# A change to a kernel

A Trainium2 kernel in Tile. Each change is traced through the code before it is run; then its result is given, and at the end why.

## The inputs

From the reference program:

~~~python
D_MODEL = 1024
BATCH = 1
SEQ = 256
DEPTH = 2
D_FF = 2816
NORM_EPS = 1e-6
FFN_RES_WEIGHT = 0.5
GM_WIDTH = 512
GM_GROUPS = 4
GM_CHUNK = 128
RET_HEADS = 4
RET_DK = 64
RET_DV = 128
RET_CHUNK = 128
NSA_HEADS = 8
NSA_KV = 2
NSA_REP = NSA_HEADS // NSA_KV
NSA_DH = 64
CMP_LEN = 32
CMP_STRIDE = 16
CMP_HIDDEN = 128
SLC_BLOCK = 64
N_SELECT = 16
WINDOW = 512
Q_BLOCK = 128
N_NSA_BRANCH = 3
N_MIXERS = 3
MIX_WIDTH = 512
IN_SPLITS = (GM_WIDTH, GM_WIDTH, RET_HEADS * RET_DK, RET_HEADS * RET_DK, RET_HEADS * RET_DV, RET_HEADS * RET_DV, NSA_HEADS * NSA_DH, 6 * NSA_KV * NSA_DH, N_NSA_BRANCH * NSA_HEADS)
D_IN = sum(IN_SPLITS)
BIG = 1e9
NEG = -1e30
kernel_name = 'hybrid_gmlp_retention_nsa_macaron'
_first_inputs = setup_inputs
_narrow_inputs = setup_inputs
~~~

The reference program's inputs, by name, type and shape:

~~~text
x: float32 [1, 256, 1024]
ffn1_norm: float32 [2, 1024]
ffn1_w1: float32 [2, 1024, 5632]
ffn1_w2: float32 [2, 2816, 1024]
mix_norm: float32 [2, 1024]
w_in: float32 [2, 1024, 3864]
gm_ln_g: float32 [2, 512]
gm_ln_b: float32 [2, 512]
gm_ws: float32 [2, 4, 128, 128]
gm_bs: float32 [2, 4, 128]
ret_gn_g: float32 [2, 512]
ret_gn_b: float32 [2, 512]
cmp_pos: float32 [2, 2, 32, 64]
cmp_w1: float32 [2, 2, 2048, 128]
cmp_w2: float32 [2, 2, 128, 64]
w_branch_out: float32 [2, 3, 512, 1024]
w_merge_gate: float32 [2, 1024, 3072]
b_merge_gate: float32 [2, 3072]
w_o: float32 [2, 1024, 1024]
ffn2_norm: float32 [2, 1024]
ffn2_w1: float32 [2, 1024, 5632]
ffn2_w2: float32 [2, 2816, 1024]
final_norm: float32 [1024]
~~~

## The kernel

This version passes the check below.

~~~python
from contextlib import ExitStack
import concourse.bass as bass
import concourse.tile as tile
from concourse import mybir
from concourse._compat import with_exitstack
F32 = mybir.dt.float32
F32R = mybir.dt.float32r
AF = mybir.ActivationFunctionType
ALU = mybir.AluOpType
AX = mybir.AxisListType
L = 2
D = 1024
T = 256
FF = 2816
NJ = FF // 128
EPS = 1e-6
NEG = -1e30
GC = 0.7978845608028654
GS = 0.21145921592590802
W2_SPLIT = (8, 8, 6)
SLOT = 1024
AHEAD = 2
FFN_SPLIT = 7
MIX_SPLIT = 5
HID = (2, 4, 5, 7)
WIDE = 7
W1_WIDE = 1
W1_WIDE_END = 22
WARM = 12
WAIT_NORM = 3.0
WAIT_POW = 1.0
WAIT_FIRST = 16.0
WAIT_FOLD = 3.0
WAIT_CMP = 7.0
WAIT_COPY = 0.5
WAIT_SCORE = 4.5
WAIT_PT = 3.5
WAIT_CB = 8.0
WAIT_GN = 3.5
WAIT_LN = 6.0
WAIT_GMLP = 10.0
def _pieces():
    w1 = [(8, 128)] * (2 * NJ)
    w2 = [(k, 128) for k in W2_SPLIT] * 8
    win = [(8, 128)] * 4 + [(3, 280), (3, 280), (2, 280)] + [(8, 128)] * 12 + [(4, 256)] * 8 + [(8, 128)] * 8
    merge = [(8, 128)] * (24 + 8 + 4)
    return (w1 + w2 + win + merge + [(8, 128)] * 8 + w1 + w2) * L
@with_exitstack
def tile_hybrid_block(
    ctx: ExitStack,
    tc: tile.TileContext,
    w: bass.AP,
    x: bass.AP,
    norms: bass.AP,
    gn: bass.AP,
    bmg: bass.AP,
    lnp: bass.AP,
    bs: bass.AP,
    wst: bass.AP,
    cw2: bass.AP,
    cpos: bass.AP,
    c_sq: bass.AP,
    c_alibi: bass.AP,
    c_decay: bass.AP,
    c_cmp: bass.AP,
    c_vm: bass.AP,
    out: bass.AP,
):
    nc = tc.nc
    PSUM = bass.MemoryType.PSUM
    const = ctx.enter_context(tc.tile_pool(name="const", bufs=1))
    ring = ctx.enter_context(tc.tile_pool(name="ring", bufs=1))
    act = ctx.enter_context(tc.tile_pool(name="act", bufs=1))
    ps = ctx.enter_context(tc.tile_pool(name="ps", bufs=1, space=PSUM))
    ctx.enter_context(tc.manual_schedule(engines={mybir.EngineType.PE}))
    uid = [0]
    def nm(s):
        uid[0] += 1
        return f"{s}_{uid[0]}"
    def ctile(shape, src, eng, name, bufs=1):
        t = const.tile(shape, F32, tag=name, name=nm(name), bufs=bufs)
        eng.dma_start(t, src)
        return t
    def s8(dt=F32R):
        return act.tile([128, 2, 4, 256], dt, tag="s8", name=nm("s8"), bufs=6)
    def flat8(dt=F32):
        t = s8(dt)
        return [t[:, i].rearrange("p a b -> p (a b)") for i in range(2)]
    def x16():
        return act.tile([128, 2, 8, 256], F32R, tag="xhl", name=nm("xhl"), bufs=2)
    def t2(tag="t2", bufs=6):
        return act.tile([128, 512], F32, tag=tag, name=nm(tag), bufs=bufs)
    def small(n, tag="small", bufs=22):
        return act.tile([128, n], F32, tag=tag, name=nm(tag), bufs=bufs)
    def pmm():
        return ps.tile([128, 512], F32, tag="mm", name=nm("mm"), bufs=2)
    def psc():
        return ps.tile([128, 512], F32, tag="sc", name=nm("sc"), bufs=3)
    def pso():
        return ps.tile([128, 512], F32, tag="o", name=nm("o"), bufs=1)
    def pms():
        return ps.tile([128, 512], F32, tag="ms", name=nm("ms"), bufs=2)
    V = nc.vector
    S = nc.scalar
    G = nc.gpsimd
    clk = [0.0]
    sides = []
    def mm(o, lhsT, rhs, start, stop):
        nc.tensor.matmul(o, lhsT=lhsT, rhs=rhs, start=start, stop=stop)
        n = 1
        for d in rhs.shape[1:]:
            n *= d
        if lhsT.dtype == F32R:
            clk[0] += max(n / 2400.0, 0.107) + 0.0025
        else:
            clk[0] += max(4 * n / 2400.0, 0.214)
    def transpose(o, i):
        nc.tensor.transpose(o, i, ident)
        clk[0] += 0.109
    class Side:
        def __init__(self, gen):
            self.gen, self.wake, self.done = gen, clk[0], False
        def ready(self):
            w_ = self.wake
            return w_() if callable(w_) else clk[0] >= w_
        def step(self):
            try:
                d = next(self.gen)
                self.wake = d if callable(d) else clk[0] + d
            except StopIteration:
                self.done = True
                sides.remove(self)
    def side(gen):
        sd = Side(gen)
        sd.kind = gen.__name__
        sides.append(sd)
        return sd
    def run_sides():
        for sd in list(sides):
            if not sd.done and sd.ready():
                sd.step()
    def finish(cond, *kinds):
        while not cond():
            n = 0
            for sd in list(sides):
                if cond():
                    return
                if not sd.done and (not kinds or sd.kind in kinds) and (not callable(sd.wake) or sd.wake()):
                    sd.step()
                    n += 1
            assert n
    woff = [0]
    specs = _pieces()
    pool_lo = [8]
    queue = []
    def issue(cuts=1, between=None):
        kn, n = specs[len(queue)]
        raw = ring.tile([128, SLOT], F32, tag="raw", name=nm("raw"), bufs=3)
        hl = ring.tile([128, 2, SLOT], F32R, tag="hl", name=nm("hl"), bufs=4)
        hi, lo = hl[:, 0], hl[:, 1]
        o, m = woff[0], kn * n
        woff[0] += 128 * m
        src = w[o:o + 128 * m].rearrange("(p f) -> p f", p=128)
        for c in range(cuts):
            if between:
                between(c)
            s_ = slice(c * m // cuts, (c + 1) * m // cuts)
            nc.sync.dma_start(raw[:, s_], src[:, s_])
            S.copy(hi[:, s_], raw[:, s_])
            cut = m if cuts > 1 else (kn * pool_lo[0] // 8) * n
            for e, a, b in ((V, s_.start, min(cut, s_.stop)), (G, max(cut, s_.start), s_.stop)):
                if a < b:
                    e.tensor_tensor(out=lo[:, a:b], in0=raw[:, a:b], in1=hi[:, a:b].bitcast(F32), op=ALU.subtract)
        w3 = hl[:, :, :m].rearrange("p c (k n) -> p c k n", n=n)
        queue.append([w3[:, :, k] for k in range(kn)])
    used = [0]
    def piece(kn, n, cuts=1, between=None, ahead=AHEAD):
        if between:
            issue(cuts, between)
        i = used[0]
        while len(queue) < len(specs) and len(queue) <= i + ahead:
            issue({1: 4, 2: 2}.get(len(queue), 1))
        used[0] += 1
        assert specs[i] == (kn, n)
        r, queue[i] = queue[i], None
        return r
    def mm_feat(o, wk, ak, first, last):
        n = len(wk)
        for i in range(n):
            wh, wl = wk[i][:, 0], wk[i][:, 1]
            ah, al = ak[i][:, 0], ak[i][:, 1]
            mm(o, lhsT=wh, rhs=ah, start=first and i == 0, stop=False)
            mm(o, lhsT=wh, rhs=al, start=False, stop=False)
            mm(o, lhsT=wl, rhs=ah, start=False, stop=last and i == n - 1)
            yield
    def mm_wide(o, wk, ak, first, last):
        n = len(wk)
        for i in range(n):
            mm(o.rearrange("p (a b) -> p a b", a=2), lhsT=wk[i][:, 0], rhs=ak[i], start=first and i == 0, stop=False)
            mm(o[:, 0:256], lhsT=wk[i][:, 1], rhs=ak[i][:, 0], start=False, stop=last and i == n - 1)
            yield
    def mm_pair(os_, wks, ak):
        n = len(ak)
        for i0, i1 in ((0, n - 2), (n - 2, n)):
            for o, wk in zip(os_, wks):
                yield from mm_feat(o, wk[i0:i1], ak[i0:i1], i0 == 0, i1 == n)
    def mm_tok(o, wk, ak, half, first, last):
        n = len(wk)
        t = slice(half * 128, half * 128 + 128)
        for i in range(n):
            wh, wl = wk[i][:, 0], wk[i][:, 1]
            ah, al = ak[i][:, 0], ak[i][:, 1]
            mm(o, lhsT=ah[:, t], rhs=wh, start=first and i == 0, stop=False)
            mm(o, lhsT=ah[:, t], rhs=wl, start=False, stop=False)
            mm(o, lhsT=al[:, t], rhs=wh, start=False, stop=last and i == n - 1)
            yield
    C = {}
    BF = mybir.dt.bfloat16
    g_norm = const.tile([128, 7, 8], F32, tag="gnorm", name="gnorm")
    nc.scalar.dma_start(g_norm, norms)
    xall = const.tile([128, 8, 256], F32, tag="x", name="x")
    xs = [xall[:, k] for k in range(8)]
    ones = const.tile([128, 128], F32, tag="ones", name="ones")
    G.memset(ones, 1.0)
    mhalf = const.tile([128, 4], F32, tag="mhalf", name="mhalf")
    G.memset(mhalf, -0.5)
    S.activation(mhalf[:, 2:4], mhalf[:, 0:2], AF.Copy)
    def warm(n):
        wp = pso()
        for i in range(n):
            nc.tensor.matmul(wp[:, 0:128], lhsT=ones, rhs=ones, start=True, stop=True)
    warm(WARM)
    def norm_begin(i):
        st = {"i": i, "n": 0, "q": []}
        if i < 6:
            hl = x16()
            st["h"], st["l"] = hl[:, 0], hl[:, 1]
            st["a"] = [hl[:, :, k] for k in range(8)]
        st["acc"] = act.tile([128, 256], F32, tag="acc", name=nm("acc"), bufs=1)
        return st
    def norm_tile(st, k, late=False):
        if st["i"] < 6:
            g = g_norm[:, st["i"], k:k + 1]
            S.activation(st["h"][:, k], xs[k], AF.Copy, scale=g)
            V.scalar_tensor_tensor(st["l"][:, k], xs[k], g, st["h"][:, k].bitcast(F32), op0=ALU.mult, op1=ALU.subtract)
        if late:
            return
        square(st, k)
    def square(st, k):
        last = st["n"] == 7 and st["i"] > 0
        if st["n"] == 0:
            G.tensor_tensor(out=st["acc"], in0=xs[k], in1=xs[k], op=ALU.mult)
        else:
            q = act.tile([128, 256], F32, tag="sq", name=nm("sq"), bufs=2)
            if last and st["i"] < 6:
                S.activation(q, xs[k], AF.Square)
            else:
                (V if last else G).tensor_tensor(out=q, in0=xs[k], in1=xs[k], op=ALU.mult)
            if last and st["i"] == 6:
                st["sq"] = q
            else:
                (V if last else G).tensor_tensor(out=st["acc"], in0=st["acc"], in1=q, op=ALU.add)
        st["n"] += 1
    def norm_col(st):
        p = pms()
        parts = [st["acc"]] + ([st["sq"]] if "sq" in st else [])
        for h in range(2):
            for n, t in enumerate(parts):
                mm(p[:, h:h + 1], lhsT=t[:, h * 128:h * 128 + 128], rhs=ones[:, 0:1], start=n == 0, stop=n == len(parts) - 1)
        c = small(2, "col", 2)
        V.tensor_scalar(c, p[:, 0:2], 1.0 / D, EPS, op0=ALU.mult, op1=ALU.add)
        r = small(2, "rcol", 2)
        G.tensor_tensor(out=r, in0=c, in1=mhalf[:, 0:2], op=ALU.pow)
        return r
    def norm_end(st, d0=WAIT_NORM, d1=WAIT_POW):
        yield d0
        r = norm_col(st)
        yield d1
        q = pms()
        for h in range(2):
            transpose(q[:, h * 128:h * 128 + 128], r[:, h:h + 1].to_broadcast([128, 128]))
        st["r"], st["R"] = r, q[:, 0:256]
        if st["i"] < 6:
            st["R"] = act.tile([128, 256], F32, tag="R", name=nm("R"), bufs=2)
            V.tensor_copy(st["R"], q[:, 0:256])
        for f in st["q"]:
            f()
    def when_scaled(st, f):
        if "R" in st:
            f()
        else:
            st["q"].append(f)
    def scaled(st):
        return lambda: "R" in st
    def x_update(d, p, nst):
        for i in range(0, p.shape[-1], 256):
            V.scalar_tensor_tensor(xs[d], p[:, i:i + 256], 0.5, xs[d], op0=ALU.mult, op1=ALU.add)
        norm_tile(nst, d)
    def ffn(st, nxt, first=False, load=None):
        hs = []
        t4 = []
        def evac(j, p):
            R2 = st["R"][:, None, :].to_broadcast([128, 2, 256])
            if j % 4 == 0:
                t4[:] = [s8()]
            h4, l4 = t4[0][:, 0], t4[0][:, 1]
            t, u = t2(), t2()
            t3 = t.rearrange("p (a b) -> p a b", a=2)
            if isinstance(p, list):
                for n in range(2):
                    S.copy(t3[:, n], p[n][:, 256:512])
                    V.tensor_tensor(out=t3[:, n], in0=p[n][:, 0:256], in1=t3[:, n], op=ALU.add)
                V.tensor_tensor(out=t3, in0=t3, in1=R2, op=ALU.mult)
            elif isinstance(p, tuple):
                for n in range(2):
                    V.tensor_tensor(out=t3[:, n], in0=p[n][:, 0:256], in1=st["R"], op=ALU.mult)
            else:
                V.tensor_tensor(out=t3, in0=p.rearrange("p (a b) -> p a b", a=2), in1=R2, op=ALU.mult)
            S.activation(u[:, 0:256], t[:, 0:256], AF.Silu)
            V.tensor_tensor(out=u[:, 256:512], in0=u[:, 0:256], in1=t[:, 256:512], op=ALU.mult)
            S.copy(h4[:, j % 4], u[:, 256:512])
            V.tensor_tensor(out=l4[:, j % 4], in0=u[:, 256:512], in1=h4[:, j % 4].bitcast(F32), op=ALU.subtract)
            hs.append(t4[0][:, :, j % 4])
        for j in range(NJ):
            if j == 4:
                pool_lo[0] = FFN_SPLIT
                if load is not None:
                    side(loads(load))
            wide = W1_WIDE <= j < W1_WIDE_END if not first else 4 <= j < W1_WIDE_END
            p = [pmm(), psc()] if wide else pmm() if j % 2 == 0 else psc()
            if wide:
                for half in range(2):
                    yield from mm_wide(p[half], piece(8, 128), st["a"], True, True)
                when_scaled(st, lambda j=j, p=p: evac(j, p))
                continue
            if j == 0 and not first:
                wks = [piece(8, 128), piece(8, 128)]
                p = (p, psc())
                yield from mm_pair([p[0][:, 0:256], p[1][:, 0:256]], wks, st["a"])
            for half in range(2):
                if j == 0 and not first:
                    break
                if first and j == 0 and half == 0:
                    def xload(c):
                        nc.sync.dma_start(xall[:, 2 * c:2 * c + 2], x[:, 2 * c:2 * c + 2])
                        for k in (2 * c, 2 * c + 1):
                            norm_tile(st, k, True)
                    wk = piece(8, 128, 4, xload)
                    for k in range(8):
                        square(st, k)
                else:
                    wk = piece(8, 128)
                yield from mm_feat(p[:, half * 256:half * 256 + 256], wk, st["a"], True, True)
            when_scaled(st, lambda j=j, p=p: evac(j, p))
        if len(hs) < NJ:
            finish(scaled(st))
        pool_lo[0] = 8
        nst = norm_begin(nxt)
        for d in range(8):
            p = pmm()
            f, o = (mm_wide, p) if d < WIDE else (mm_feat, p[:, 0:256])
            k = 0
            for n in W2_SPLIT:
                wk = piece(n, 128)
                yield from f(o, wk, hs[k:k + n], k == 0, k + n == NJ)
                k += n
            x_update(d, o, nst)
        side(norm_end(nst))
        return nst
    def gelu2(z, o, n):
        q = t2()[:, :n]
        S.activation(q, z, AF.Square, scale=GS)
        V.scalar_tensor_tensor(q, q, 1.0, z, op0=ALU.add, op1=ALU.mult)
        S.activation(q, q, AF.Tanh, scale=GC)
        V.scalar_tensor_tensor(o, q, 1.0, z, op0=ALU.add, op1=ALU.mult)
    P = {}
    def loads(l):
        yield 0.0
        if l == 0:
            C["alibi"] = const.tile([128, 8, 256], BF, tag="alibi", name="alibi")
            tmp = s8(F32)
            for i in range(2):
                nc.sync.dma_start(tmp[:, i], c_alibi[:, 4 * i:4 * i + 4])
                G.tensor_copy(C["alibi"][:, 4 * i:4 * i + 4], tmp[:, i])
            C["decay"] = ctile([128, 4, 256], c_decay, nc.sync, "decay")
            C["ccmp"] = ctile([128, 2, 2, 4, 2, 16], c_cmp, nc.sync, "ccmp")
            V.tensor_tensor(out=fold, in0=ident[:, 0:30], in1=ident[:, 30:60], op=ALU.add)
            C["vm"] = ctile([128, 8], c_vm, nc.sync, "vm")
        P["lng"] = ctile([128, 2, 512], lnp[l:l + 1].to_broadcast([128, 2, 512]), nc.sync, "lng")
        P["bsb"] = ctile([128, 4, 128], bs[l:l + 1].to_broadcast([128, 4, 128]), nc.sync, "bsb")
        P["wt"] = ctile([128, 4, 128], wst[:, l], nc.sync, "wt")
        for g in range(4):
            G.tensor_tensor(out=P["wt"][:, g], in0=P["wt"][:, g], in1=tri, op=ALU.mult)
        P["w2c"] = ctile([128, 192], cw2[:, l], nc.sync, "w2c")
        P["pos"] = ctile([128, 2, 16], cpos[:, l], nc.sync, "pos")
        P["gnc"] = ctile([128, 2, 4], gn[:, l], nc.sync, "gnc")
        P["bm"] = ctile([128, 24], bmg[:, l], nc.sync, "bm")
        V.tensor_scalar(P["bm"], P["bm"], 0.5, None, op0=ALU.mult)
    def mixer(l, st, nxt):
        a = st["a"]
        lng, bsb, wt, w2c, pos, gnc, bm = (P[k] for k in ("lng", "bsb", "wt", "w2c", "pos", "gnc", "bm"))
        alibi, decay, ccmp, vm = (C[k] for k in ("alibi", "decay", "ccmp", "vm"))
        Xs = [t[:, 0:960].rearrange("p (k c n) -> p k c n", c=2, n=30) for t in flat8(F32R)]
        QT = x16()
        QS = QT[:, 0].rearrange("p (g j) t -> p g j t", g=2)
        tb = s8(F32).rearrange("p i a b -> p (i a) b")
        QZa = tb[:, 0:4].rearrange("p (b v) t -> p b v t", b=2)
        QZ = [QZa[:, b] for b in range(2)]
        kTr = [tb[:, 4], tb[:, 5]]
        vr = [tb[:, 6:8].rearrange("p a b -> p (a b)"), t2("vr2", 1)]
        for z in QZ:
            G.memset(z[0:64, 1], 0.0)
            G.memset(z[64:128, 0], 0.0)
        dd, AT0 = flat8()
        AT1, sg = flat8()
        vls, gus = flat8()
        yns = dd.rearrange("p (i a) -> p i a", i=2)
        dd = dd.rearrange("p (i v t) -> p i v t", i=2, v=2)
        sg = sg.rearrange("p (h t) -> p h t", h=4)
        ATs = [AT0, AT1]
        VZ = [QT[:, 1, 4 * i:4 * i + 4].rearrange("p a b -> p (a b)").rearrange("p (k b c d) -> p k b c d", k=2, b=2, c=4) for i in range(2)]
        for z in VZ:
            G.memset(z.bitcast(F32)[:, :, :, 1:3], 0.0)
        KK = act.tile([128, 2, 2, 528], F32R, tag="ks", name=nm("ks"), bufs=1)
        G.memset(KK.bitcast(F32)[:, :, :, 0:16], 0.0)
        KS = [KK[:, 0], KK[:, 1]]
        HX = act.tile([128, 4, 2, 16], F32, tag="hx", name=nm("hx"), bufs=1)
        G.memset(HX, 0.0)
        VC = t2("vc", 1).rearrange("p (j c) -> p j c", j=4)
        yh, yl, yt, ms = {}, {}, {}, []
        ev = set()
        def new_y(b):
            yt[b] = s8()
            yh[b], yl[b] = yt[b][:, 0], yt[b][:, 1]
        new_y(1)
        def has(*names):
            return lambda: all(n in ev for n in names)
        def mirror(lo, hi):
            yield WAIT_COPY
            f = KK.bitcast(F32)
            nc.sync.dma_start(f[64:128, :, 0, lo:hi], f[0:64, :, 0, lo:hi])
            nc.sync.dma_start(f[0:64, :, 1, lo:hi], f[64:128, :, 1, lo:hi])
            ev.add(f"k{lo}")
        def split_k(src, lo, hi):
            for v in range(2):
                s_ = slice(v * 64, v * 64 + 64)
                S.copy(KS[0][s_, v, lo:hi], src(v)[s_])
                V.tensor_tensor(out=KS[1][s_, v, lo:hi], in0=src(v)[s_], in1=KS[0][s_, v, lo:hi].bitcast(F32), op=ALU.subtract)
            side(mirror(lo, hi))
        cT = t2()
        def compress():
            hid = []
            yield has("cT")
            c3 = cT.rearrange("p (i t) -> p i t", i=2)
            for v in range(2):
                nc.sync.dma_start(dd[0:64, :, v], c3[v * 64:v * 64 + 64])
                nc.sync.dma_start(dd[64:128, :, v, 0:255], c3[v * 64:v * 64 + 64, :, 1:256])
            for i in range(2):
                X = t2()[:, 0:480]
                X4 = X.rearrange("p (k v n) -> p k v n", k=16, v=2)
                for v in range(2):
                    for hf in range(2):
                        V.tensor_tensor(out=X4[:, 8 * hf:8 * hf + 8, v],
                                        in0=dd[:, i, v, 16 * hf:16 * hf + 240].rearrange("p (n s) -> p s n", s=16)[:, 0:16:2],
                                        in1=pos[:, i, 8 * hf:8 * hf + 8, None].to_broadcast([128, 8, 15]), op=ALU.add)
                Xk = X.rearrange("p (k n) -> p k n", n=30)
                S.copy(Xs[i][:, :, 0], Xk)
                V.tensor_tensor(out=Xs[i][:, :, 1], in0=Xk, in1=Xs[i][:, :, 0].bitcast(F32), op=ALU.subtract)
            for i in range(2):
                yield has(f"c1{i}")
                pc = t2()[:, 0:256]
                S.copy(pc[0:60], pcs[i][0:60, 0:256])
                yield WAIT_FOLD
                p = pms()
                for c in range(2):
                    mm(p[:, 0:30], lhsT=pc[0:60, c * 128:c * 128 + 128], rhs=fold[0:60], start=c == 0, stop=c == 1)
                h = small(64, "hid", 2)
                V.tensor_copy(h[:, 0:30], p[:, 0:30])
                gelu2(h[:, 0:30], h[:, 32:62], 30)
                hid.append(h[:, 32:62])
            for v in range(2):
                V.tensor_scalar(HX[:, :, v, 0:15], hid[1][:, None, v * 15:v * 15 + 15].to_broadcast([128, 4, 15]), 0.5, None, op0=ALU.mult)
            yield WAIT_CMP
            p = pms()
            mm(p[:, 0:30], lhsT=w2c[:, 0:128], rhs=hid[0], start=True, stop=True)
            kc = small(32, "hid", 2)
            V.tensor_scalar(kc[:, 0:30], p[:, 0:30], 0.5, None, op0=ALU.mult)
            split_k(lambda v: kc[:, v * 15:v * 15 + 15], 0, 15)
            p = pms()
            mm(p[:, 0:64], lhsT=HX.rearrange("p j g n -> p (j g n)"), rhs=w2c[:, 128:192], start=True, stop=True)
            V.tensor_tensor(out=VC.rearrange("p j (g d) -> p (j g) d", d=64), in0=p[:, None, 0:64].to_broadcast([128, 8, 64]),
                            in1=vm[:, :, None].to_broadcast([128, 8, 64]), op=ALU.mult)
            new_y(0)
            ev.add("cmp")
        pcs = []
        def hidden(n):
            i, hf = n // 2, n % 2
            if hf == 0:
                pcs.append(pms())
            wk = piece(8, 128)
            for k in range(8):
                mm(pcs[i][0:60, 0:256].rearrange("p (c n) -> p c n", c=2), lhsT=Xs[i][:, 8 * hf + k].rearrange("p c n -> p (c n)"), rhs=wk[k],
                   start=hf == 0 and k == 0, stop=hf == 1 and k == 7)
                yield
            if hf:
                ev.add(f"c1{i}")
        gate = []
        os, scs = {}, {}
        def unit(qt, g):
            qs = slice(qt * 128, qt * 128 + 128)
            nk = 128 * (qt + 1)
            if g == 0:
                scs[qt] = act.tile([128, 128], F32, tag="scc", name=nm("scc"), bufs=2)
            sc4 = scs[qt].rearrange("p (j g n) -> p j g n", j=4, g=2)
            Ps = []
            prev = {(0, 1): "t00", (1, 0): "t01", (1, 1): "t10"}.get((qt, g))
            for j in range(4):
                if j == 1 and prev:
                    yield has(prev)
                q_ = QS[:, g, j, qs]
                if qt == 0:
                    p = psc()
                    for i in range(2):
                        mm(p[:, 0:288].rearrange("p (b n) -> p b n", b=2), lhsT=q_, rhs=KS[i][:, g, 0:512].rearrange("p (b n) -> p b n", b=2)[:, :, 0:144],
                           start=i == 0, stop=i == 1)
                    sv = [p[:, 16:144], p[:, 160:288]]
                else:
                    p, p2 = psc(), psc()
                    for i in range(2):
                        mm(p[:, 0:272], lhsT=q_, rhs=KS[i][:, g, 0:272], start=i == 0, stop=i == 1)
                    for i in range(2):
                        mm(p2[:, 0:256], lhsT=q_, rhs=KS[i][:, g, 272:528], start=i == 0, stop=i == 1)
                    sv = [p[:, 16:272], p2[:, 0:256]]
                Pt = act.tile([128, 2, 256], F32, tag="P", name=nm("P"), bufs=5)
                mx = small(2)
                sm = small(2)
                for b in range(2):
                    V.tensor_tensor_reduce(out=Pt[:, b, 0:nk], in0=sv[b], in1=alibi[:, g * 4 + j, 256 - nk:256], scale=1.0,
                                           scalar=-3e38, op0=ALU.add, op1=ALU.max, accum_out=mx[:, b:b + 1])
                V.tensor_tensor(out=sc4[:, j, g], in0=p[:, 0:16], in1=ccmp[:, 0, qt, j, g], op=ALU.add)
                V.tensor_scalar(mx, mx, -1.0, None, op0=ALU.mult)
                for b in range(2):
                    S.activation(Pt[:, b, 0:nk], Pt[:, b, 0:nk], AF.Exp, bias=mx[:, b:b + 1], accum_out=sm[:, b:b + 1])
                cf = small(2)
                V.reciprocal(cf, sm)
                V.tensor_tensor(out=cf, in0=cf, in1=gate[qt][:, g * 4 + j, 1:3], op=ALU.mult)
                V.tensor_scalar(Pt[:, 0, 0:nk], Pt[:, 0, 0:nk], cf[:, 0:1], None, op0=ALU.mult)
                S.activation(Pt[:, 1, 0:nk], Pt[:, 1, 0:nk], AF.Copy, scale=cf[:, 1:2])
                Ps.append(Pt)
                yield WAIT_SCORE
            ev.add(f"s{qt}{g}")
            yield 2.5
            if g == 0:
                if qt == 1:
                    yield has("yc0")
                os[qt] = pso()
            o = os[qt]
            banks = [(b, kb) for b in range(2) for kb in range(qt + 1)]
            PT = {}
            def pv(n):
                b, kb = banks[n]
                ph, pl = PT.pop(n)
                vh, vl_ = (VZ[i][:, kb, b, 2 * g:2 * g + 2].rearrange("p c d -> p (c d)") for i in range(2))
                mm(o, lhsT=vh, rhs=ph, start=g == 0 and n == 0, stop=False)
                mm(o, lhsT=vl_, rhs=ph, start=False, stop=False)
                mm(o, lhsT=vh, rhs=pl, start=False, stop=False)
            for n, (b, kb) in enumerate(banks):
                pt = psc()
                for j in range(4):
                    transpose(pt[:, j * 128:j * 128 + 128], Ps[j][:, b, kb * 128:kb * 128 + 128])
                ph = act.tile([128, 512], F32R, tag="ph", name=nm("ph"), bufs=2)
                pl = act.tile([128, 512], F32R, tag="pl", name=nm("pl"), bufs=1)
                S.copy(ph, pt)
                V.tensor_tensor(out=pl, in0=pt, in1=ph.bitcast(F32), op=ALU.subtract)
                PT[n] = (ph, pl)
                if n == len(banks) - 1:
                    ev.add(f"t{qt}{g}")
                yield WAIT_PT
                pv(n)
            ev.add(f"u{qt}{g}")
        def cmp_branch(qt):
            yield has(f"s{qt}0", f"s{qt}1")
            sc = scs[qt]
            s3 = sc.rearrange("p (h n) -> p h n", n=16)
            mx = small(8)
            V.tensor_reduce(out=mx, in_=s3, axis=AX.X, op=ALU.max)
            V.tensor_tensor(out=s3, in0=s3, in1=mx[:, :, None].to_broadcast([128, 8, 16]), op=ALU.subtract)
            S.activation(sc, sc, AF.Exp)
            yield 2.0
            V.tensor_tensor(out=sc, in0=sc, in1=ccmp[:, 1, qt].rearrange("p j g n -> p (j g n)"), op=ALU.mult)
            sm = small(8)
            V.tensor_reduce(out=sm, in_=s3, axis=AX.X, op=ALU.add)
            V.tensor_scalar(sm, sm, 1e-30, None, op0=ALU.max)
            V.reciprocal(sm, sm)
            V.tensor_tensor(out=sm.rearrange("p (j g) -> p g j", g=2), in0=sm.rearrange("p (j g) -> p g j", g=2),
                            in1=gate[qt][:, :, 0].rearrange("p (g j) -> p g j", g=2), op=ALU.mult)
            V.tensor_tensor(out=s3, in0=s3, in1=sm[:, :, None].to_broadcast([128, 8, 16]), op=ALU.mult)
            yield WAIT_CB
            p = pms()
            transpose(p[:, 0:128], sc)
            ct = act.tile([128, 128], F32, tag="sct", name=nm("sct"), bufs=1)
            S.copy(ct, p[:, 0:128])
            yield 3.0
            yield has(f"u{qt}0", f"u{qt}1", "yalloc")
            o = os[qt]
            for j in range(4):
                mm(o[:, j * 128:j * 128 + 128], lhsT=VC[:, j], rhs=ct, start=False, stop=j == 3)
            qs = slice(qt * 128, qt * 128 + 128)
            o3 = o.rearrange("p (j t) -> p j t", j=4)
            S.copy(yh[2][:, :, qs], o3)
            V.tensor_tensor(out=yl[2][:, :, qs], in0=o3, in1=yh[2][:, :, qs].bitcast(F32), op=ALU.subtract)
            ev.add(f"yc{qt}")
        def attention():
            yield has("cmp", "q", "k0", "k16", "v")
            yield 4.0
            for qt in range(2):
                for g in range(2):
                    side(unit(qt, g))
                    yield has(f"s{qt}{g}")
                side(cmp_branch(qt))
        def retention():
            yield has("qr", "kr")
            yield 2.0
            AT = []
            for b in range(2):
                for jb in range(2):
                    ni = 256 - 128 * jb
                    p = pms()
                    p3 = p[:, 0:2 * ni].rearrange("p (h i) -> p h i", h=2)
                    mm(p3, lhsT=kTr[b][:, jb * 128:jb * 128 + 128], rhs=QZ[b][:, :, jb * 128:256], start=True, stop=True)
                    A3 = ATs[b][:, 512 * jb:512 * jb + 2 * ni].rearrange("p (h i) -> p h i", h=2)
                    V.tensor_tensor(out=A3, in0=p3, in1=decay[:, 2 * b:2 * b + 2, 0:ni], op=ALU.mult)
                    AT.append(A3)
                    yield 2.5
            yield has("vr", "cmp")
            yield 1.5
            for it in range(2):
                o = pms()
                for h in range(4):
                    for jb in range(it + 1):
                        mm(o[:, h * 128:h * 128 + 128], lhsT=AT[2 * (h // 2) + jb][:, h % 2, (it - jb) * 128:(it - jb) * 128 + 128],
                           rhs=vr[jb][:, h * 128:h * 128 + 128], start=jb == 0, stop=jb == it)
                stt = small(24, "bn", 2)
                mv = small(8)
                mv3 = mv.rearrange("p (h c) -> p h c", c=2)
                for h in range(4):
                    V.bn_stats(stt[:, h * 6:h * 6 + 6], o[:, h * 128:h * 128 + 128])
                    V.bn_aggr(mv3[:, h], stt[:, h * 6:h * 6 + 6])
                rs = small(8)
                V.tensor_scalar(rs[:, 0:4], mv3[:, :, 1], EPS, None, op0=ALU.add)
                G.tensor_tensor(out=rs[:, 4:8], in0=rs[:, 0:4], in1=mhalf, op=ALU.pow)
                yn = yns[:, it]
                yield WAIT_GN
                for h in range(4):
                    V.tensor_scalar(yn[:, h * 128:h * 128 + 128], o[:, h * 128:h * 128 + 128], mv3[:, h, 0:1], rs[:, 4 + h:5 + h],
                                    op0=ALU.subtract, op1=ALU.mult)
            yield 7.0
            yield has("sg")
            yield 2.0
            for it in range(2):
                yn = yns[:, it]
                p = pms()
                y = t2()
                ts_ = slice(it * 128, it * 128 + 128)
                for h in range(4):
                    hs = slice(h * 128, h * 128 + 128)
                    transpose(p[:, hs], yn[:, hs])
                for h in range(4):
                    hs = slice(h * 128, h * 128 + 128)
                    S.activation(y[:, hs], p[:, hs], AF.Identity, scale=gnc[:, 0, h:h + 1], bias=gnc[:, 1, h:h + 1])
                y3 = y.rearrange("p (h t) -> p h t", h=4)
                V.tensor_tensor(out=y3, in0=y3, in1=sg[:, :, ts_], op=ALU.mult)
                S.activation(yh[1][:, :, ts_], y3, AF.Copy, scale=0.5)
                V.scalar_tensor_tensor(yl[1][:, :, ts_], y3, 0.5, yh[1][:, :, ts_].bitcast(F32), op0=ALU.mult, op1=ALU.subtract)
            mt = s8(F32)
            ms.extend([mt[:, 0], mt[:, 1]])
            new_y(2)
            ev.update(("yb", "yalloc"))
        u2 = {}
        vl = []
        def gv_evac(c):
            def f(p):
                for h in range(2):
                    S.activation(vls[:, 512 * h + c * 256:512 * h + c * 256 + 256], p[:, h * 256:h * 256 + 256], AF.Copy, scale=st["r"][:, h:h + 1])
                if c:
                    side(gv_norm())
            return f
        def gv_norm():
            yield 0.0
            v2 = [vls[:, 512 * h:512 * h + 512] for h in range(2)]
            for h in range(2):
                gelu2(v2[h], v2[h], 512)
            yield 3.0
            mvs, rss = [], []
            for h in range(2):
                stt = small(6, "bn", 2)
                mv = small(2)
                V.bn_stats(stt, v2[h])
                V.bn_aggr(mv, stt)
                rs = small(2)
                V.tensor_scalar(rs[:, 0:1], mv[:, 1:2], 4 * EPS, None, op0=ALU.add)
                G.tensor_tensor(out=rs[:, 1:2], in0=rs[:, 0:1], in1=mhalf[:, 0:1], op=ALU.pow)
                mvs.append(mv)
                rss.append(rs)
            yield WAIT_LN
            for h in range(2):
                V.tensor_scalar(v2[h], v2[h], mvs[h][:, 0:1], rss[h][:, 1:2], op0=ALU.subtract, op1=ALU.mult)
                G.tensor_tensor(out=v2[h], in0=v2[h], in1=lng[:, 0], op=ALU.mult)
                G.tensor_tensor(out=v2[h], in0=v2[h], in1=lng[:, 1], op=ALU.add)
                vl.append(v2[h])
            ev.add("gv")
        def gmlp(g, z):
            yield lambda: 0 in yh and "gv" in ev
            yield WAIT_GMLP
            q = pms()
            for n in range(2):
                mm(q[:, n * 128:n * 128 + 128], lhsT=vl[n][:, g * 128:g * 128 + 128], rhs=wt[:, g], start=True, stop=True)
            y = t2()
            V.tensor_tensor(out=y[:, 0:256].rearrange("p (n t) -> p n t", n=2), in0=q[:, 0:256].rearrange("p (n t) -> p n t", n=2),
                            in1=bsb[:, g:g + 1].to_broadcast([128, 2, 128]), op=ALU.add)
            V.scalar_tensor_tensor(y[:, 256:512], y[:, 0:256], 0.5, z, op0=ALU.mult, op1=ALU.mult)
            S.copy(yh[0][:, g], y[:, 256:512])
            V.tensor_tensor(out=yl[0][:, g], in0=y[:, 256:512], in1=yh[0][:, g].bitcast(F32), op=ALU.subtract)
            ev.add(f"ya{g}")
        side(compress())
        side(attention())
        side(retention())
        def feat(n, f, pair=False, after=None):
            for j in range(0, n, 2):
                p = pmm()
                if pair:
                    p = (p[:, 0:256], psc()[:, 0:256])
                    wks = [piece(8, 128), piece(8, 128)]
                    yield from mm_pair(p, wks, a)
                    when_scaled(st, lambda p=p: f(0, p))
                    return
                else:
                    for i in range(2):
                        wk = piece(8, 128)
                        yield from mm_feat(p[:, i * 256:i * 256 + 256], wk, a, True, True)
                        if after is not None and after + j + i in HID:
                            yield from hidden(HID.index(after + j + i))
                when_scaled(st, lambda j=j, p=p: f(j, p.rearrange("p (a b) -> p a b", a=2)))
        def R2():
            return st["R"][:, None, :].to_broadcast([128, 2, 256])
        def tok(cuts, n, f):
            if n > 256:
                ps_ = [psc(), pmm()]
                k = 0
                for m in cuts:
                    wk = piece(m, n)
                    for i in range(m):
                        for h in range(2):
                            yield from mm_tok(ps_[h][:, 0:n], wk[i:i + 1], a[k:k + 1], h, k == 0, k == 7)
                        k += 1
                for h in range(2):
                    when_scaled(st, lambda h=h: f(h, ps_[h]))
            else:
                wk = []
                for i, m in enumerate(cuts):
                    wk += piece(m, n, ahead=min(AHEAD, 3 - i))
                p = pmm()
                for h in range(2):
                    yield from mm_tok(p[:, h * n:h * n + n], wk, a, h, True, True)
                when_scaled(st, lambda: f(p))
        def f_c(i, o):
            for n in range(2):
                V.tensor_tensor(out=cT[:, n * 256:n * 256 + 256], in0=o[n], in1=st["R"], op=ALU.mult)
            ev.add("cT")
        def f_qr(j, o):
            for v in range(2):
                s_ = slice(v * 64, v * 64 + 64)
                V.tensor_tensor(out=QZa[s_, :, v], in0=o[s_], in1=R2()[s_], op=ALU.mult)
            ev.add("qr")
        def f_k(j, o):
            kf = t2()
            V.tensor_tensor(out=kf.rearrange("p (a b) -> p a b", a=2), in0=o, in1=R2(), op=ALU.mult)
            split_k(lambda v: kf, 16, 528)
        def f_v(h, p):
            t = t2()
            S.activation(t[:, 0:280], p[:, 0:280], AF.Copy, scale=st["r"][:, h:h + 1])
            t4 = t[:, 0:256].rearrange("p (b c d) -> p b c d", b=2, c=2)
            for b in range(2):
                S.copy(VZ[0][:, h, b, 0:4:3], t4[:, b])
                V.tensor_tensor(out=VZ[1][:, h, b, 0:4:3], in0=t4[:, b], in1=VZ[0][:, h, b, 0:4:3].bitcast(F32), op=ALU.subtract)
            gt = small(24, "gate", 2)
            S.activation(gt, t[:, 256:280], AF.Tanh, scale=0.5)
            V.tensor_scalar(gt, gt, 0.5, 0.5, op0=ALU.mult, op1=ALU.add)
            gate.append(gt.rearrange("p (h b) -> p h b", b=3))
            if h:
                ev.add("v")
        def f_q(j, o):
            qf = t2()
            q3 = qf.rearrange("p (a b) -> p a b", a=2)
            V.scalar_tensor_tensor(q3, o, 0.125, R2(), op0=ALU.mult, op1=ALU.mult)
            ql = act.tile([128, 2, 256], F32R, tag="ql", name=nm("ql"), bufs=1)
            for v in range(2):
                s_ = slice(v * 64, v * 64 + 64)
                S.copy(QS[s_, v, j:j + 2], q3[s_])
                V.tensor_tensor(out=ql[s_], in0=q3[s_], in1=QS[s_, v, j:j + 2].bitcast(F32), op=ALU.subtract)
            f = QS.bitcast(F32)
            nc.sync.dma_start(f[64:128, 0, j:j + 2], ql.bitcast(F32)[0:64])
            nc.sync.dma_start(f[0:64, 1, j:j + 2], ql.bitcast(F32)[64:128])
            if j == 2:
                ev.add("q")
        def f_kr(b, o):
            V.tensor_tensor(out=tb[:, 4:6], in0=o, in1=R2(), op=ALU.mult)
            ev.add("kr")
        def f_vr(c):
            def f(p):
                for h in range(2):
                    S.activation(vr[h][:, c * 256:c * 256 + 256], p[:, h * 256:h * 256 + 256], AF.Copy, scale=st["r"][:, h:h + 1])
                if c:
                    ev.add("vr")
            return f
        def f_g(j, o):
            z, t = t2(), t2()
            V.tensor_tensor(out=z.rearrange("p (a b) -> p a b", a=2), in0=o, in1=R2(), op=ALU.mult)
            S.activation(t, z, AF.Tanh, scale=0.5)
            V.scalar_tensor_tensor(sg[:, j:j + 2].rearrange("p a b -> p (a b)"), t, 1.0, z, op0=ALU.add, op1=ALU.mult)
            if j == 2:
                ev.add("sg")
        def f_u(g, o):
            z = t2()
            V.tensor_tensor(out=z.rearrange("p (a b) -> p a b", a=2), in0=o, in1=R2(), op=ALU.mult)
            gu = gus[:, 256 * g:256 * g + 512]
            gelu2(z, gu, 512)
            side(gmlp(g, gu[:, 0:256]))
            side(gmlp(g + 1, gu[:, 256:512]))
        yield from feat(2, f_c, True)
        yield from feat(2, f_k)
        yield from tok((3, 3, 2), 280, f_v)
        pool_lo[0] = MIX_SPLIT
        yield from feat(4, f_q, after=0)
        yield from feat(2, f_qr, after=4)
        yield from feat(2, f_kr, after=6)
        for c in range(2):
            yield from tok((4, 4), 256, gv_evac(c))
        for c in range(2):
            yield from tok((4, 4), 256, f_vr(c))
        yield from feat(4, f_u)
        yield from feat(4, f_g)
        def gates(idx):
            p = pmm()
            for n, i in enumerate(idx):
                wk = piece(8, 128)
                yield from mm_feat(p[:, n * 256:n * 256 + 256], wk, a, True, True)
            t = t2("tg", 2)
            V.tensor_tensor(out=t.rearrange("p (a b) -> p a b", a=2), in0=p.rearrange("p (a b) -> p a b", a=2), in1=R2(), op=ALU.mult)
            for n, i in enumerate(idx):
                h = t[:, n * 256:n * 256 + 256]
                S.activation(h, h, AF.Tanh, scale=0.5, bias=bm[:, i:i + 1])
            return t
        def outs(pairs, wks, alloc=pmm):
            p = alloc()
            for n, (b, d) in enumerate(pairs):
                yield from mm_feat(p[:, n * 256:n * 256 + 256], wks[n], [yt[b][:, :, k] for k in range(4)], True, True)
            return p
        mv_ = []
        t_prev = yield from gates((0, 8))
        for d in range(8):
            if d < 7:
                t_next = yield from gates((d + 1, d + 9))
            if d == 0:
                finish(has("ya0", "ya1", "ya2", "ya3", "yb"), "retention", "gmlp", "gv_norm")
                mv_.extend(m.rearrange("p a b -> p (a b)") for m in ms)
            wk = piece(8, 128)
            p = yield from outs(((0, d), (1, d)), (wk[0:4], wk[4:8]))
            u = t2()
            V.scalar_tensor_tensor(u, t_prev, 1.0, p, op0=ALU.add, op1=ALU.mult)
            G.tensor_tensor(out=ms[d // 4][:, d % 4], in0=u[:, 0:256], in1=u[:, 256:512], op=ALU.add)
            t_prev = t_next
        t_prev = yield from gates((16, 17))
        mx_ = {}
        def split_mix(d, n):
            src = mv_[d // 4][:, d % 4 * 256:(d % 4 + n) * 256]
            h = mx_["h"][:, d:d + n].rearrange("p a b -> p (a b)")
            S.copy(h, src)
            V.tensor_tensor(out=mx_["l"][:, d:d + n].rearrange("p a b -> p (a b)"), in0=src, in1=h.bitcast(F32), op=ALU.subtract)
        for d in range(0, 8, 2):
            if d < 6:
                t_next = yield from gates((d + 18, d + 19))
            if d == 4:
                mx_["t"] = x16()
                mx_["h"], mx_["l"] = mx_["t"][:, 0], mx_["t"][:, 1]
                split_mix(0, 2)
                split_mix(2, 2)
            if d == 0:
                finish(has("yc0", "yc1"))
            wk = piece(8, 128)
            if d < 6:
                p = yield from outs(((2, d), (2, d + 1)), (wk[0:4], wk[4:8]), psc)
                dst = mv_[d // 4][:, d % 4 * 256:d % 4 * 256 + 512]
                u = t2()
                V.scalar_tensor_tensor(u, t_prev, 1.0, p, op0=ALU.add, op1=ALU.mult)
                G.tensor_tensor(out=dst, in0=dst, in1=u, op=ALU.add)
                if d == 4:
                    split_mix(4, 2)
            else:
                u = t2()
                for n in range(2):
                    p = yield from outs(((2, d + n),), (wk[4 * n:4 * n + 4],), psc)
                    h = u[:, n * 256:n * 256 + 256]
                    V.scalar_tensor_tensor(h, t_prev[:, n * 256:n * 256 + 256], 1.0, p[:, 0:256], op0=ALU.add, op1=ALU.mult)
                    dst = ms[1][:, 2 + n]
                    V.tensor_tensor(out=dst, in0=dst, in1=h, op=ALU.add)
                    split_mix(d + n, 1)
            t_prev = t_next
        nst = norm_begin(nxt)
        mk = [mx_["t"][:, :, k] for k in range(8)]
        p = (pmm()[:, 0:256], psc()[:, 0:256])
        yield from mm_pair(p, [piece(8, 128), piece(8, 128)], mk)
        for d in range(2):
            x_update(d, p[d], nst)
        for d in range(2, 8):
            p = pmm()
            f, o = (mm_wide, p) if d < WIDE else (mm_feat, p[:, 0:256])
            yield from f(o, piece(8, 128), mk, True, True)
            x_update(d, o, nst)
        side(norm_end(nst))
        return nst
    def drive(gen):
        while True:
            try:
                next(gen)
            except StopIteration as e:
                return e.value
            run_sides()
    def first_norm(st):
        yield 0.0
        nc.sync.dma_start(sq3, c_sq)
        yield from norm_end(st, WAIT_FIRST, 2.5)
    st = norm_begin(0)
    sq3 = const.tile([128, 2, 128], F32, tag="sq3", name="sq3")
    ident, tri = sq3[:, 0, :], sq3[:, 1, :]
    fold = const.tile([128, 30], F32, tag="fold", name="fold")
    side(first_norm(st))
    for l in range(L):
        st = drive(ffn(st, 3 * l + 1, l == 0, l))
        st = drive(mixer(l, st, 3 * l + 2))
        pool_lo[0] = 8
        st = drive(ffn(st, 3 * l + 3))
    finish(scaled(st))
    for k, n in ((0, 1), (1, 2), (3, 2), (5, 2), (7, 1)):
        t = t2()[:, 0:n * 256].rearrange("p (a b) -> p a b", b=256)
        for i in range(n):
            S.activation(t[:, i], xs[k + i], AF.Copy, scale=g_norm[:, 6, k + i:k + i + 1])
        V.tensor_tensor(out=t, in0=t, in1=st["R"][:, None, :].to_broadcast([128, n, 256]), op=ALU.mult)
        nc.sync.dma_start(out[:, k:k + n], t)
def _lay_out(inp):
    import numpy as np
    f = np.float32
    a = {k: np.ascontiguousarray(v) for k, v in inp.items()}
    parts = []
    def put(m, kn):
        n = m.shape[1]
        for k in range(0, m.shape[0], kn * 128):
            b = m[k:k + kn * 128].reshape(-1, 128, n)
            parts.append(b.transpose(1, 0, 2).reshape(-1))
    def put_w2(m):
        for d in range(8):
            k = 0
            for n in W2_SPLIT:
                put(m[k * 128:(k + n) * 128, d * 128:(d + 1) * 128], n)
                k += n
    def put_w1(m):
        for j in range(NJ):
            put(m[:, j * 128:(j + 1) * 128], 8)
            put(m[:, FF + j * 128:FF + (j + 1) * 128], 8)
    for l in range(L):
        put_w1(a["ffn1_w1"][l])
        put_w2(a["ffn1_w2"][l])
        wi = a["w_in"][l]
        kv = wi[:, 3072:3840].reshape(D, 6, 128)
        for c in (0, 1, 2, 4):
            put(kv[:, c], 8)
        put(np.concatenate([kv[:, 3], kv[:, 5], wi[:, 3840:3864]], axis=1), 3)
        c1 = a["cmp_w1"][l].reshape(4, 1024, 128)
        q = wi[:, 2560:3072].reshape(D, 2, 4, 64)
        for j in range(8):
            put(q[:, :, j].reshape(D, 128) if j < 4 else wi[:, 512 + j * 128:640 + j * 128], 8)
            if j in HID:
                put(c1[HID.index(j)], 8)
        for c in range(2):
            put(wi[:, 512 + c * 256:768 + c * 256], 4)
        for c in range(2):
            put(wi[:, 1536 + c * 256:1792 + c * 256], 4)
        for c in range(4):
            put(wi[:, c * 128:c * 128 + 128], 8)
        for c in range(4):
            put(wi[:, 2048 + c * 128:2176 + c * 128], 8)
        bo = a["w_branch_out"][l]
        bo_ab = bo[0:2].reshape(1024, D)
        bo_c = bo[2].reshape(2, 4, 64, D).transpose(1, 0, 2, 3).reshape(512, D)
        def put_gate(c):
            put(a["w_merge_gate"][l][:, c * 128:c * 128 + 128], 8)
        put_gate(0)
        put_gate(8)
        for d in range(8):
            if d < 7:
                put_gate(d + 1)
                put_gate(d + 9)
            put(bo_ab[:, d * 128:d * 128 + 128], 8)
        put_gate(16)
        put_gate(17)
        for d in range(0, 8, 2):
            if d < 6:
                put_gate(d + 18)
                put_gate(d + 19)
            put(np.concatenate([bo_c[:, d * 128:d * 128 + 128], bo_c[:, d * 128 + 128:d * 128 + 256]], axis=0), 8)
        for d in range(8):
            put(a["w_o"][l][:, d * 128:d * 128 + 128], 8)
        put_w1(a["ffn2_w1"][l])
        put_w2(a["ffn2_w2"][l])
    o = {}
    o["w"] = np.concatenate(parts)
    o["x"] = a["x"][0].T.reshape(8, 128, T).transpose(1, 0, 2)
    nr = [a[n][l] for l in range(L) for n in ("ffn1_norm", "mix_norm", "ffn2_norm")] + [a["final_norm"]]
    o["norms"] = np.stack(nr).reshape(7, 8, 128).transpose(2, 0, 1)
    o["gn"] = np.stack([a["ret_gn_g"], a["ret_gn_b"]], axis=1).reshape(L, 2, 4, 128).transpose(3, 0, 1, 2)
    o["bmg"] = a["b_merge_gate"].reshape(L, 24, 128).transpose(2, 0, 1)
    o["lnp"] = np.stack([a["gm_ln_g"], a["gm_ln_b"]], axis=1)
    o["bs"] = a["gm_bs"]
    o["wst"] = a["gm_ws"].transpose(3, 0, 1, 2)
    c2 = a["cmp_w2"]
    o["cw2"] = np.concatenate([c2[:, 0], c2[:, 0], c2[:, 1]], axis=2).transpose(1, 0, 2)
    o["cpos"] = a["cmp_pos"].reshape(L, 2, 16, 128).transpose(3, 0, 1, 2)
    p = np.arange(128)
    sq = np.zeros((128, 2, 128), f)
    sq[:, 0] = np.eye(128)
    sq[:, 1] = p[None, :] >= p[:, None]
    o["c_sq"] = sq
    slope = (2.0 ** -(np.arange(8) + 1.0)).reshape(2, 4)
    dist = (128 + p[:, None] - np.arange(256)[None, :]).astype(np.float64)
    al = np.zeros((128, 8, 256), f)
    for j in range(4):
        for g in range(2):
            al[:, g * 4 + j] = np.where(dist >= 0, -slope[g, j] * dist, NEG)
    o["c_alibi"] = al
    gam = np.log((1.0 - 2.0 ** (-5.0 - np.arange(4, dtype=f))).astype(f)).astype(np.float64)
    df = (np.arange(256)[None, :] - p[:, None]).astype(np.float64)
    o["c_decay"] = np.stack([np.where(df >= 0, np.exp(gam[h] * np.maximum(df, 0)) * 0.125, 0.0) for h in range(4)], axis=1).astype(f)
    cm = np.zeros((128, 2, 2, 4, 2, 16), f)
    for qt in range(2):
        dc = (qt * 128 + p[:, None] - (np.arange(16) * 16 + 31)[None, :]).astype(np.float64)
        ok = (dc >= 0) & (np.arange(16) < 15)[None, :]
        for j in range(4):
            for g in range(2):
                cm[:, 0, qt, j, g] = np.where(ok, -slope[g, j] * dc, NEG)
                cm[:, 1, qt, j, g] = ok
    o["c_cmp"] = cm
    jj, gg = p // 32, p // 16 % 2
    o["c_vm"] = (np.arange(8)[None, :] == (jj * 2 + gg)[:, None]).astype(f)
    return {k: np.ascontiguousarray(v) for k, v in o.items()}
_ORDER = ["w", "x", "norms", "gn", "bmg", "lnp", "bs", "wst", "cw2", "cpos", "c_sq", "c_alibi", "c_decay", "c_cmp", "c_vm"]
def kernel(**inputs):
    import numpy as np
    import concourse.bacc as bacc
    from concourse.bass_utils import run_bass_kernel_spmd
    laid = _lay_out(inputs)
    nc = bacc.Bacc("TRN2", target_bir_lowering=False, num_devices=1)
    arrays, args = {}, []
    for name in _ORDER:
        v = laid[name]
        arrays[f"in_{name}_dram"] = v
        args.append(nc.dram_tensor(f"in_{name}_dram", v.shape, mybir.dt.from_np(v.dtype), kind="ExternalInput").ap())
    args.append(nc.dram_tensor("out_0_dram", (128, 8, T), F32, kind="ExternalOutput").ap())
    with tile.TileContext(nc) as tc:
        tile_hybrid_block(tc, *args)
    r = run_bass_kernel_spmd(nc, [arrays], core_ids=[0])
    got = np.asarray(r.results[0]["out_0_dram"])
    return np.ascontiguousarray(got.transpose(1, 0, 2).reshape(D, T).T)[None]
~~~

## The check

Each version is built for the chip and then run in the instruction-level simulator with its race detector on. The run must end, and the outputs must be finite and agree with the reference within bounds. A version can fail by a data race, a semaphore race, a deadlock, NaN or inf, wrong values, a read of memory that it has not written, or a refusal by the build. The simulator fills memory that was never written with NaN and refuses most reads of bytes that still belong to an earlier tile. Tile gives a tile its slot at its first write; tiles of one tag take their slots in the order in which the code first writes them, while other ready work may be reordered; a deadlock over slots is found when the kernel is built.

## Change 1, to the kernel above

~~~diff
--- before.py
+++ after.py
@@ -26,10 +26,10 @@
 WIDE = 7
 W1_WIDE = 1
 W1_WIDE_END = 22
-WARM = 12
+WARM = 11
 WAIT_NORM = 3.0
 WAIT_POW = 1.0
-WAIT_FIRST = 16.0
+WAIT_FIRST = 18.0
 WAIT_FOLD = 3.0
 WAIT_CMP = 7.0
 WAIT_COPY = 0.5
@@ -73,6 +73,7 @@
     act = ctx.enter_context(tc.tile_pool(name="act", bufs=1))
     ps = ctx.enter_context(tc.tile_pool(name="ps", bufs=1, space=PSUM))
     ctx.enter_context(tc.manual_schedule(engines={mybir.EngineType.PE}))
+    const.tile([128, 24], F32, tag="align", name="align")
     uid = [0]
     def nm(s):
         uid[0] += 1
@@ -90,7 +91,7 @@
         return act.tile([128, 2, 8, 256], F32R, tag="xhl", name=nm("xhl"), bufs=2)
     def t2(tag="t2", bufs=6):
         return act.tile([128, 512], F32, tag=tag, name=nm(tag), bufs=bufs)
-    def small(n, tag="small", bufs=22):
+    def small(n, tag="small", bufs=19):
         return act.tile([128, n], F32, tag=tag, name=nm(tag), bufs=bufs)
     def pmm():
         return ps.tile([128, 512], F32, tag="mm", name=nm("mm"), bufs=2)
@@ -193,6 +194,14 @@
             mm(o, lhsT=wh, rhs=al, start=False, stop=False)
             mm(o, lhsT=wl, rhs=ah, start=False, stop=last and i == n - 1)
             yield
+    def mm_chunks(o, wk, ak):
+        for c in range(4):
+            for j, (cw, ca) in enumerate(((0, 0), (0, 1), (1, 0))):
+                for k in (2 * c, 2 * c + 1):
+                    mm(o, lhsT=wk[k][:, cw], rhs=ak[k][:, ca], start=k == 0 and j == 0, stop=k == 7 and j == 2)
+            yield
+    def gate_pool(t):
+        G.tensor_copy(small(1), t.bitcast(F32)[:, 0:1])
     def mm_wide(o, wk, ak, first, last):
         n = len(wk)
         for i in range(n):
@@ -346,10 +355,12 @@
                         for k in (2 * c, 2 * c + 1):
                             norm_tile(st, k, True)
                     wk = piece(8, 128, 4, xload)
+                    gate_pool(queue[2][7][:, 1])
                     for k in range(8):
                         square(st, k)
-                else:
-                    wk = piece(8, 128)
+                    yield from mm_chunks(p[:, 0:256], wk, st["a"])
+                    continue
+                wk = piece(8, 128)
                 yield from mm_feat(p[:, half * 256:half * 256 + 256], wk, st["a"], True, True)
             when_scaled(st, lambda j=j, p=p: evac(j, p))
         if len(hs) < NJ:
~~~

### Trace

**Step 1. The hunks.**
- `WARM` 12 to 11: one fewer warm matmul into the tag "o" tile.
- `WAIT_FIRST` 16.0 to 18.0: the first delay of `norm_end` inside `first_norm`, counted on the build-time clock `clk`.
- `const.tile([128, 24], ..., tag="align")`: a new tag, nothing bound to it.
- `small` bufs 22 to 19: tag "small" in pool `act`.
- New `mm_chunks`: 24 matmuls with a yield after every 6. New `gate_pool`: a GpSimd copy into a "small" tile from an `hl` ring slot.
- `ffn`, first layer, j = 0, half 0: calls `gate_pool(queue[2][7][:, 1])`, then `mm_chunks`, then `continue`. Other halves keep `mm_feat`. Tags mm, hl, small.

**Step 2. WARM.** `warm` writes `wp[:, 0:128]` with start and stop both true on each trip, and nothing reads it. Trips 0, 5 and 10 are alike. `clk` is not advanced by it, because it calls `nc.tensor.matmul` directly. Closed.

**Step 3. The "align" tile.** No line writes or reads it. A slot is given at the first write, so it is never placed. No access can fail on it.

**Step 4. `gate_pool`'s operands.** At the call, `piece(8, 128, 4, xload)` has run `issue(cuts, between)`, making `len(queue)` 1, and then, with i = 0 and AHEAD 2, the loop issues until `len(queue)` is 3. Hence `queue[2]` exists, and only `queue[0]` has become None. `queue[2][7]` is `w3[:, :, 7]`, shape [128, 2, 128]; `[:, 1]` is the lo half, [128, 128]; column 0 is read as F32. Its writer is the subtract in `issue`: `queue[2]` was issued with cuts 2, so cut = m and VectorE writes all of lo. The read is traced after that write, so Tile orders them. Both operands lie in SBUF, legal for GpSimd. The copy waits for piece 2; piece 2 uses the third raw slot and third hl slot (3 and 4 exist), so it waits on no matmul. Closed without a cycle.

**Step 5. `mm_chunks` accumulation.** c = 0 runs k = 0, 1 for hi·hi, then hi·lo, then lo·hi; start only at k = 0, j = 0. c = 2 covers k = 4, 5 with no flag. c = 3 ends at k = 7, j = 2 with stop. The same 24 products as `mm_feat` are summed. Half 1 then opens with start on the same bank; that clears written bits of half 0, but not data, and half 0 is finished. Values hold. Does the coarser yield matter? `drive` calls `run_sides` only at yields, so side timing moves. That goes to Step 7.

**Step 6. `small` with 19 slots.** In `unit`, each j takes three: mx, sm, cf, whose last readers are all in that same j. The one `gate_pool` tile is written once and never read, so it frees after its write. No holding of 19 at once is visible in this stretch; the early part of the program uses only that one.

**Step 7. Is R made before the mm slots run out?** In the first `ffn`, every `evac` is queued by `when_scaled` until `st["R"]` exists. The tiles taken are: j = 0 `pmm()`, j = 1 `psc()`, j = 2 `pmm()`, j = 3 `psc()`, j = 4 (wide) `[pmm(), psc()]`. Tag mm has `bufs=2`, so the j = 4 `pmm` needs the j = 0 tile released. That release needs `evac(0)`, which multiplies by `st["R"]`, which is copied from the PE transposes in `norm_end`. PE is under `manual_schedule`, so its order is trace order. The transposes must therefore be traced before the first `mm_wide` matmul of j = 4.

The clock: an F32R matmul with n = 256 costs max(0.1067, 0.107) + 0.0025 = 0.1095. A half is 24 of them, 2.628; four j's are 8 halves, 21.024.

With the changed code:
- `side(first_norm(st))` starts with wake 0. The first yield of `mm_chunks` is at clk 0.657; `first_norm` steps to `yield 0.0`.
- At the second yield, clk 1.314, it issues the `sq3` DMA and enters `norm_end`, yielding 18.0: wake 19.314.
- `mm_chunks` ends at 2.628. Each later `mm_feat` yield adds 0.3285. The 51st gives 2.628 + 16.7535 = 19.3815, the first value not below 19.314. Seven halves have 56 such yields, so 5 remain.
- There `norm_col` runs: i = 0 has no "sq", so two F32 matmuls at 0.214 each take clk to 19.8095. The `yield d1` is 2.5: wake 22.3095.
- The 5 remaining yields add 1.6425, so j = 3 ends at clk 21.452. That is below 22.3095, and the transposes have not been traced.

**Step 8. Does anything else advance the side or the clock first?** After j = 3 the loop goes to j = 4: `side(loads(load))`, whose work uses DMA, GpSimd and VectorE; no `mm` and no clock. `finish(scaled(st))` comes only after the whole j loop. The next actions are `p = [pmm(), psc()]` and `mm_wide(p[0], ...)`, with one step costing 0.2158 + 0.1095 = 0.3253. The clock reads 21.777, 22.103, 22.428 after three steps; only the third reaches 22.3095. So three steps, six matmuls, into the third mm tile precede the two R transposes in PE's order.

**Step 9. Would the old constants have fitted?** With yields each 0.3285 and 16.0, the side enters `norm_end` at 0.657, wakes at 16.657, runs `norm_col` at 16.7535, reaches 17.1815, and wakes at 19.6815, before 21.452. The passing code therefore agrees with this model, with about 1.8 to spare; the longer wait adds 2 and the coarser yields 0.657, which is more.

**Step 10. Can the third tile get a slot otherwise?** The j = 0 tile's readers are in `evac(0)`: `V.tensor_tensor(out=t3, in0=p..., in1=R2)`. R2 is a view of the R tile, written by `V.tensor_copy(st["R"], q[:, 0:256])` from the transposes' PSUM tile q. The transposes sit behind the blocked `mm_wide` on PE. The j = 2 tile waits for the same R. Reordering other engines does not help, and PE may not be reordered. The cycle is closed: `mm_wide` waits for the slot, the slot for `evac(0)`, `evac(0)` for R, R for the transposes, the transposes for `mm_wide`.

**Step 11. Weighing.** The gating copy, the chunked matmuls, the unused tile and the smaller pool show no fault in the lines followed. The late R is certain on every schedule, since clk is computed while tracing and carries no chance. The forecast is a slot deadlock on tag mm, found while the kernel is built, before any value is computed.

Verdict before the run: it deadlocks (chance of passing: 4 in 100).

### Result

The version deadlocked.

~~~text
DeadlockException: Deadlock detected!
Tile ks_1255_9011 (needed by I-9012, InstMemset from kernel.py::436) is waiting for a slot of tag 'ks' of pool 'act' (bufs=1); all of that tag's slots are held by ks_282_2080.
Tile hx_1256_9013 (needed by I-9014, InstMemset from kernel.py::439) is waiting for a slot of tag 'hx' of pool 'act' (bufs=1); all of that tag's slots are held by hx_283_2082.
Tile mm_39_413 (needed by I-421, InstMatmult from kernel.py::110) is waiting for a slot of tag 'mm' of pool 'ps' (bufs=2); all of that tag's slots are held by mm_26_288, mm_4_94.
Tile lng_1031_7403 (needed by I-7404, InstDMACopy from kernel.py::83) is waiting for a slot of tag 'lng' of pool 'const' (bufs=1); all of that tag's slots are held by lng_47_438.
Tile bsb_1032_7405 (needed by I-7406, InstDMACopy from kernel.py::83) is waiting for a slot of tag 'bsb' of pool 'const' (bufs=1); all of that tag's slots are held by bsb_48_440.
Tile wt_1033_7407 (needed by I-7408, InstDMACopy from kernel.py::83) is waiting for a slot of tag 'wt' of pool 'const' (bufs=1); all of that tag's slots are held by wt_49_442.
Tile w2c_1034_7413 (needed by I-7414, InstDMACopy from kernel.py::83) is waiting for a slot of tag 'w2c' of pool 'const' (bufs=1); all of that tag's slots are held by w2c_50_448.
Tile pos_1035_7415 (needed by I-7416, InstDMACopy from kernel.py::83) is waiting for a slot of tag 'pos' of pool 'const' (bufs=1); all of that tag's slots are held by pos_51_450.
Tile gnc_1036_7417 (needed by I-7418, InstDMACopy from kernel.py::83) is waiting for a slot of tag 'gnc' of pool 'const' (bufs=1); all of that tag's slots are held by gnc_52_452.
Tile bm_1037_7419 (needed by I-7420, InstDMACopy from kernel.py::83) is waiting for a slot of tag 'bm' of pool 'const' (bufs=1); all of that tag's slots are held by bm_53_454.
[cut]
~~~

## Trying a fix

Steps 7 to 10 found this fault. mm_39_413, needed by I-421 (InstMatmult), is the third mm tile; mm_26_288 and mm_4_94 are those of j = 2 and j = 0. `WAIT_FIRST = 18.0` set it off; the R transposes must be traced before j = 4. The message is cut.

~~~diff
--- before.py
+++ after.py
@@ -30,5 +30,5 @@
 WAIT_NORM = 3.0
 WAIT_POW = 1.0
-WAIT_FIRST = 18.0
+WAIT_FIRST = 16.0
 WAIT_FOLD = 3.0
 WAIT_CMP = 7.0
~~~

The side now wakes at 17.314, `norm_col` is traced at 17.4105 and leaves the clock at 17.8385, so the transposes are due at 20.3385, before j = 3 ends at 21.452. The margin is about 1.1. The chunked matmuls, gate copy and unused tile stay. The remaining risk is the 19 slots of `small`, or an order fault that the deadlock hid; the later matmul order should match the passing kernel. Chance of passing: 92 in 100.

The patched version passed the check.

The run confirms that with `WAIT_FIRST = 16.0` the build orders every instruction and the values hold in the simulator; the patched version was not run on a chip. The patch cures the fault for the check and gives up the longer first wait. The other hunks passed together, and none was tested alone. The transposes are traced at 20.4665, three yields before j = 3 ends; no other place needs mending.

## Why change 1 failed

The deciding rule comes from the code and the message: a held tile is freed by its `evac`, which `when_scaled` postpones until `st["R"]` exists, and `manual_schedule` keeps PE in traced order. The transposes that make R must therefore be traced before the first matmul into the third tile of tag mm. Before the change, `WAIT_FIRST = 16.0` with a yield every 0.3285 of clock kept that order.

On a chip. The build stops while the instructions are being ordered, so no program exists and nothing reaches a chip.

The trace in hindsight. Step 7 decided it, with Steps 8 and 10, and these three hold. Applied to the old `mm_feat` with 18.0, the same count gives 21.6525, past 21.452, so the longer wait alone suffices (not run). Step 6's "No holding of 19 at once is visible" covered only the stretch followed; the patched version keeps 19 small slots, the unused tile, `gate_pool` and `mm_chunks`, and it passed with them. No second fault showed.

To carry over. When a tracing-time delay or the yield spacing changes for a side generator feeding a manually ordered PE, recount the clock and check that its PE instructions are still traced before the first PE instruction that writes a tile whose slot is freed only through their result.
